# A change to a kernel

A Trainium2 kernel in raw Bass. Each change is traced through the code before it is run; then its result is given, and at the end why.

## The inputs

From the reference program:

~~~python
D_MODEL = 1024
BATCH = 1
SEQ = 256
DEPTH = 2
DEC_BATCH = 8
DEC_SEQ = 1
PAST_LEN = 2048
PAGE_SIZE = 128
RWKV_HEADS = 8
RWKV_HEAD_DIM = 64
RWKV_WIDTH = RWKV_HEADS * RWKV_HEAD_DIM
DECAY_LORA = 64
ICLR_LORA = 64
GATE_LORA = 128
GN_EPS = 64e-5
MLA_HEADS = 8
QK_NOPE_DIM = 64
QK_ROPE_DIM = 32
V_HEAD_DIM = 64
MLA_WIDTH = MLA_HEADS * V_HEAD_DIM
Q_LORA = 256
KV_LORA = 128
ROPE_THETA = 10000.0
MLA_SCALE = (QK_NOPE_DIM + QK_ROPE_DIM) ** -0.5
Q_BLOCK = 128
RWKV_PROJ = 3 * RWKV_WIDTH + DECAY_LORA + ICLR_LORA + GATE_LORA
MLA_PROJ = Q_LORA + KV_LORA + QK_ROPE_DIM
IN_PROJ = RWKV_PROJ + MLA_PROJ
MIX_WIDTH = RWKV_WIDTH + MLA_WIDTH
N_MEM = 256
MEM_HEADS = 4
MEM_HEAD_DIM = D_MODEL // MEM_HEADS
D_FF = 2816
RMS_EPS = 1e-6
kernel_name = 'hymba_rwkv7_mla_macaron_step'
~~~

The reference program's inputs, by name, type and shape:

~~~text
x_prompt: float32 [1, 256, 1024]
x_sample: float32 [8, 1, 1024]
cache_ckv: float32 [2, 160, 128, 128]
cache_krope: float32 [2, 160, 128, 32]
state_wkv: float32 [2, 8, 8, 64, 64]
state_shift: float32 [2, 8, 1792]
cache_mem_k: float32 [2, 8, 256, 4, 256]
cache_mem_v: float32 [2, 8, 256, 4, 256]
page_table: int32 [8, 16]
mem_prompt: float32 [1, 256, 1024]
norm_ffn1: float32 [2, 1024]
ffn1_w_gate: float32 [2, 1024, 2816]
ffn1_w_up: float32 [2, 1024, 2816]
ffn1_w_down: float32 [2, 2816, 1024]
norm_mix: float32 [2, 1024]
w_in: float32 [2, 1024, 2208]
shift_mu: float32 [2, 1792]
rwkv_w0: float32 [2, 512]
rwkv_w_up: float32 [2, 64, 512]
rwkv_a0: float32 [2, 512]
rwkv_a_up: float32 [2, 64, 512]
rwkv_g_up: float32 [2, 128, 512]
rwkv_k_k: float32 [2, 512]
rwkv_k_a: float32 [2, 512]
rwkv_r_k: float32 [2, 8, 64]
rwkv_gn_w: float32 [2, 512]
rwkv_gn_b: float32 [2, 512]
mla_q_norm: float32 [2, 256]
mla_w_uq: float32 [2, 256, 768]
mla_kv_norm: float32 [2, 128]
mla_w_uk: float32 [2, 128, 8, 64]
mla_w_uv: float32 [2, 128, 8, 64]
w_out: float32 [2, 1024, 1024]
norm_cross: float32 [2, 1024]
norm_mem: float32 [2, 1024]
mem_w_q: float32 [2, 1024, 1024]
mem_w_k: float32 [2, 1024, 1024]
mem_w_v: float32 [2, 1024, 1024]
mem_w_o: float32 [2, 1024, 1024]
norm_ffn2: float32 [2, 1024]
ffn2_w_gate: float32 [2, 1024, 2816]
ffn2_w_up: float32 [2, 1024, 2816]
ffn2_w_down: float32 [2, 2816, 1024]
norm_final: float32 [1024]
~~~

## The kernel

This version passes the check below. Parts that the changes do not touch are left out, as marked.

~~~python
from contextlib import ExitStack
import numpy as np
import concourse.bass as bass
from concourse import mybir
ALU = mybir.AluOpType
ACT = mybir.ActivationFunctionType
AX = mybir.AxisListType
F32 = mybir.dt.float32
I32 = mybir.dt.int32
P = 128
DEPTH, D, SEQ, NS = 2, 1024, 256, 8
NT = SEQ + NS
KD = D // P
FF = 2816
KF = FF // P
H, HD = 8, 64
NJ = H // 2
RW = 14
NOPE, ROPE, CL = 64, 32, 128
QT = 2
PAST, PAGE = 2048, 128
JS = PAST // P
REC = 2 * CL + ROPE
SLOTS = 4
CHUNK = 64
LEVELS = 6
MH, MD, NM = 4, 256, 256
MLA_SCALE = (NOPE + ROPE) ** -0.5
MEM_SCALE = MD ** -0.5
RMS_EPS, GN_EPS = 1e-6, 64e-5
DECAY_C = float(np.exp(-0.5))
NEG = -1e30
VEC = {}
for _name, _tiles in (("ffn1", 8), ("mix", 8), ("cross", 8), ("ffn2", 8), ("mem", 8), ("mu", 14), ("w0", 4),
                      ("a0", 4), ("k_k", 4), ("k_a", 4), ("r_k", 4), ("gn_w", 4), ("gn_b", 4), ("q_norm", 2),
                      ("kv_norm", 1)):
    VEC[_name] = (sum(t for _, t in VEC.values()), _tiles)
NV = sum(t for _, t in VEC.values())
CON = {}
for _name, _cols in (("ident", P), ("blk", P), ("rot", P), ("sel", 4 * P), ("cos", NT), ("sin", NT),
                     ("causal", P), ("pick", H), ("mk", 2 * CHUNK), ("mb", 2 * CHUNK), ("lvl", LEVELS * CHUNK), ("neg0", CHUNK), ("eye", CHUNK),
                     ("keep", SEQ)):
    CON[_name] = (sum(t for _, t in CON.values()), _cols)
NC_ = sum(t for _, t in CON.values())
SW = {}
for _name, _cols in (("uq_nope", QT * NJ * P), ("uq_rope", QT * 2 * P), ("uk", NJ * CL), ("uv", H * HD),
                     ("wa_up", H * HD), ("g_up", H * HD)):
    SW[_name] = (sum(t for _, t in SW.values()), _cols)
NSW = sum(t for _, t in SW.values())
C_IN, C_OUT, C_Q, C_MEMK, C_MEMV, C_O = 0, 9, 13, 17, 21, 25
# ... lines 51 to 56 stand in the diff
        self.name, self.sem, self.unit, self.where = name, sem, unit, where
        self.base, self.per = total
        self.count = {"before": 0, "layer": 0, "after": 0}
    def by(self, instruction, times=1):
        instruction.then_inc(self.sem, self.unit)
        self.count[self.where["phase"]] += times
    def grant(self, engine):
        engine.sem_inc(self.sem, self.unit)
        self.count["before"] += 1
    def at(self, k):
        phase = self.where["phase"]
        if phase == "before":
            return self.sem, self.unit * k
        if phase == "after":
            return self.sem, self.unit * (self.base + DEPTH * self.per + k)
        return self.sem, self.where["layer"] * (self.unit * self.per) + (k + self.base) * self.unit
class Milestone:
    def __init__(self, shared, place):
        self.shared, self.place = shared, place
    def by(self, instruction):
        self.shared.by(instruction)
        self.place = self.shared.count["layer"]
    def at(self, k):
        return self.shared.at(self.place)
MILESTONES = {
    "tensor_milestones": "ckv_turned qs_ready snew_ready stats_turned weights_turned sv_turned so_turned gn_mean bonus_ready gn_var "
                         "gate_up",
    "vector_milestones": "cq_ready ckv_ready kr_ready qs_out s_gaps s_weights s_picked kk_raw logw_ready sv_ready state_ready so_ready so_out "
                         "rkr_ready centred bonus_out memg_ready ms_less_max "
                         "ms_prob_ready",
    "scalar_milestones": "kk_squared decay_ready iclr_ready sv_decay sv_tok_ready s_shares gd_ready gn_squared gate_out ms_exp_ready",
}
MILESTONE_OF = {name: shared for shared, names in MILESTONES.items() for name in names.split()}
class Chain:
    def __init__(self, engine, done):
        self.engine, self.done = engine, done
    def __call__(self, instruction, signal=None):
        signal = signal or self.done
        signal.by(instruction)
        events = 1 if isinstance(signal, Milestone) else signal.count[signal.where["phase"]]
        self.engine.wait_ge(*signal.at(events))
class Region:
    def __init__(self, tensor, start, end):
        self.tensor, self.at, self.end = tensor, start, end
    def take(self, *dims, parts=P):
        n = int(np.prod(dims))
# ... lines 103 to 110 left out
def build(nc, t, totals):
# ... lines 112 to 114 left out
    def signal(name):
        if name in MILESTONE_OF:
            if name not in milestones:
                milestones[name] = Milestone(signal(MILESTONE_OF[name]), totals.get(name, 1))
            return milestones[name]
        if name not in signals:
            unit = 16 if "loaded" in name or "spread" in name or name == "stored" else 1
            signals[name] = Signal(name, ctx.enter_context(nc.semaphore(name)), totals.get(name, (0, 0)), where, unit)
        return signals[name]
    def sbuf(name, shape, dtype=F32):
        return ctx.enter_context(nc.sbuf_tensor(name, shape, dtype))
    with ctx:
        ctx.enter_context(nc.allow_non_contiguous_dma("small strided pieces"))
        bank = [ctx.enter_context(nc.psum_tensor(f"bank{i}", [P, 512], F32)) for i in range(8)]
# ... lines 129 to 184 left out
        ckv_tok = r.take(2, CL)
        stat = r.take(10, H)
        s_bias = r.take(NS)
        s_sum = r.take(NS)
        s_o = r.take(NS, CL)
# ... lines 190 to 195 left out
        s_pt = r.take(2, JS, H)
# ... lines 197 to 204 left out
        s_tok = r.take(CL, parts=NS)
# ... lines 206 to 283 left out
        def _(sp):
# ... lines 285 to 319 left out
            def blocks(layer):
                for n in range(C_BLOCKS):
                    if n == C_OUT + 1:
                        for b in range(2, NS):
                            sp.wait_ge(*signal("pv_ready").at(b - 1))
                            sp.sem_inc(signal("record_free").sem, 1)
                            for j in range(SP_PAGES):
                                load_page(layer, b, j)
                    sp.wait_ge(*(used(n - C_SLOTS) if n >= C_SLOTS else signal("cross_ready").at(0)))
                    signal(f"block_loaded{n % C_SLOTS}").by(
                        sp.dma_start(ring_c[:, n % C_SLOTS], t["blocks"][layer, n]))
            where["phase"] = "layer"
            with sp.Fori(0, DEPTH) as layer:
                where["layer"] = layer
                ffn(0, layer)
                blocks(layer)
                ffn(1, layer)
        @block.gpsimd
        def _(pool):
            chain = Chain(pool, signal("pool_step"))
            stored = signal("stored")
            where["phase"] = "before"
            signal("index_loaded").by(pool.dma_start(rows_idx[:], t["page_rows"]))
            signal("index_loaded").by(pool.dma_start(part_idx[:], t["page_part"]))
            page_rows = t["pages"].rearrange("l n p f -> (l n p) f")
            def gather(b):
                wait_apart(pool, signal("pv_ready").at(b - 1))
                for j in range(SP_PAGES, JS):
                    k = b * (JS - SP_PAGES) + j - SP_PAGES
                    at = bass.IndirectOffsetOnAxis(ap=rows_idx[:, k:k + 1], axis=0)
                    signal(f"rest_loaded{b % 2}").by(
                        pool.indirect_dma_start(record[b % 2][:, j, :], None, page_rows, at))
            where["phase"] = "layer"
            keep_register(pool)
            with pool.Fori(0, DEPTH) as layer:
                where["layer"] = layer
                wait_apart(pool, signal("mix_added").at(0),
                           signal("cross_added").at(0))
                signal("small_loaded").by(pool.dma_start(small[:], t["small"][layer]))
                signal("small_loaded").by(pool.dma_start(shift0[:], t["shift0"][layer]))
                wait_apart(pool, signal("ckv_ready").at(1),
                           signal("kr_ready").at(1))
                stored.by(pool.dma_start(t["o_ckv"][layer], ckv))
                stored.by(pool.dma_start(t["o_krope"][layer], kr[0:ROPE, :]))
                wait_apart(pool, signal("shifted").at(RW))
                stored.by(pool.dma_start(t["o_shift"][layer], shift_out))
                wait_apart(pool, signal("index_ready").at(0))
                signal("state_loaded").by(
                    pool.dma_start(S, t["state_wkv"][layer].rearrange("b h (a v) k -> (b h a) v k", a=2)))
                for b in range(2, 6):
                    gather(b)
                wait_apart(pool, signal("sv_tok_ready").at(1))
                signal("sv_spread").by(
                    pool.dma_start(vec_dram.rearrange("n b f -> (n b) f"), sv_tok[0:6 * NS, :]))
                wait_apart(pool, signal("sv_spread").at(1))
                for n in range(6):
                    src = vec_dram[n].rearrange("b (h k) -> (b h) k", h=H)
                    src = src.rearrange("p (o k) -> p o k", o=1).broadcast_to([NS * H, 2, HD])
                    signal("svb_loaded").by(pool.dma_start(svb[:, n, :], src))
                signal("svb_loaded").by(
                    pool.dma_start(svv, vec_dram[5].rearrange("b (g v) -> (b g) v", v=32)))
                for b in range(6, NS):
                    gather(b)
                wait_apart(pool, stored.at(3))
                wait_apart(pool, signal("state_ready").at(1))
                stored.by(pool.dma_start(t["o_wkv_s"][layer], S.rearrange("p a b -> p (a b)")))
                wait_apart(pool, signal("so_ready").at(1))
                signal("so_spread").by(
                    pool.dma_start(out_dram.rearrange("b (g v) -> (b g) v", v=32), so))
                wait_apart(pool, signal("so_spread").at(1))
                signal("so_loaded").by(pool.dma_start(so_tok[0:NS, :], out_dram))
                wait_apart(pool, stored.at(4))
                def compact(T):
                    return MB[T].rearrange("p o j a t -> p (o j) a t")[:, :, 0, :]
                def mask(ap):
                    return ap.rearrange("p (o n) -> p o n", o=1).broadcast_to([P, H, CHUNK])
                def keep_level(T, n):
                    signal("level_ready").by(
                        nc.gpsimd.tensor_tensor(Ml[T], compact(T), mask(c("lvl", LEVELS)[:, n, :]), ALU.mult))
                for T in range(2):
                    wait_apart(pool, signal("mb_out").at(T + 1))
                    keep_level(T, 1)
                    chain(nc.gpsimd.tensor_tensor(XT[T], compact(T), mask(c("lvl", LEVELS)[:, 0, :]), ALU.mult))
                    chain(nc.gpsimd.tensor_tensor(XT[T], XT[T], mask(c("eye")), ALU.add), signal("xt_begun"))
                for n in range(2, LEVELS):
                    for T in range(2):
                        wait_apart(pool, signal("y_ready").at(2 * (n - 2) + T + 1))
                        keep_level(T, n)
                wait_apart(pool, signal("z_out").at(4))
                stored.by(pool.dma_start(t["o_wkv"][layer], Z[4].rearrange("p (j v) -> p j v", j=NJ)))
                wait_apart(pool, stored.at(5))
                wait_apart(pool, signal("rwkv_mixed").at(NJ))
                signal("mem_loaded").by(pool.dma_start(memg, t["mem"]))
                def load_keys(b):
                    if b >= 2:
                        wait_apart(pool, signal("mem_k_used").at(b - 1))
                    signal(f"mem_k_loaded{b % 2}").by(
                        pool.dma_start(mem_k[:, b % 2, :], t["mem_k"][layer, b].rearrange("p a b -> p (a b)")))
                def load_values(b):
                    if b >= 2:
                        wait_apart(pool, signal("mem_v_used").at(b - 1))
                    signal(f"mem_v_loaded{b % 2}").by(
                        pool.dma_start(mem_v[:, b % 2, :], t["mem_v"][layer, b].rearrange("p a b -> p (a b)")))
                wait_apart(pool, signal("mix_added").at(KD))
                for b in range(2):
                    load_keys(b)
                    load_values(b)
                wait_apart(pool, signal("kt_out").at(KD))
                stored.by(pool.dma_start(t["o_mem_k"][layer], KT))
                for b in range(2, NS):
# ... lines 430 to 441 left out
        def _(pe):
# ... lines 443 to 483 left out
            def mixing():
# ... lines 485 to 516 left out
                uk = sw("uk", j=NJ, n=CL)
# ... lines 518 to 538 left out
            def attention():
# ... lines 540 to 582 left out
                            pe.wait_ge(*signal("wa_out").at(n - 1))
                        signal("wa_ready").by(mm(bank[6 + j % 2][:, 0:NT],
                                                 sw("wa_up")[64 * i:64 * i + 64, j * P:j * P + P],
                                                 lora[64 * i:64 * i + 64, :]))
                def turn_vectors():
                    pe.wait_ge(*signal("wa_out").at(8))
                    wait_apart(pe, signal("sv_ready").at(1))
                    for j in range(NJ):
                        last = tp(bank[7][0:6 * NS, j * P:j * P + P], sv[:, j, :, :].rearrange("p n b -> p (n b)"))
                    signal("sv_turned").by(last)
                def queries(b, what):
                    return what[:, :, b]
                def scores(b):
                    kv = record[b % 2]
                    wait_apart(pe, signal(f"past_loaded{b % 2}").at(JS + SP_PAGES * (b // 2)))
                    if b >= 2:
                        wait_apart(pe, signal(f"rest_loaded{b % 2}").at((JS - SP_PAGES) * (b // 2)))
                    if b:
                        wait_apart(pe, signal("s_exp_ready").at(b))
                    for g in range(4):
                        mm(bank[0][32 * g:32 * g + H, 0:512], queries(SEQ + b, qlat),
                           kv[:, 4 * g:4 * g + 4, 0:CL], True, False)
                    for q in range(4):
                        for g in range(4):
                            out = bank[0][32 * g:32 * g + H, 0:512].rearrange("p (j k) -> p j k", j=4)
                            last = mm(out[:, :, 32 * q:32 * q + 32], queries(b, qr_group[:, q]),
                                      kv[:, 4 * g:4 * g + 4, 2 * CL:REC], False, q == 3)
                    signal("s_ready").by(last)
                def turn(b):
                    wait_apart(pe, signal("s_exp_ready").at(b + 1))
                    if b:
                        wait_apart(pe, signal("pt_out").at(b))
                    for i in range(4):
                        last = tp(bank[2][:, i * P:i * P + P], s_prob[:, b % 2, i * P:i * P + P])
                    signal("pt_ready").by(last)
                def values(b):
                    kv = record[b % 2]
                    wait_apart(pe, signal("pt_out").at(b + 1))
                    if b:
                        wait_apart(pe, signal("o_rows").at(b))
                    for i in range(4):
                        for g in range(4):
                            last = mm(bank[4][32 * g:32 * g + H, 0:CL], s_pt[:, b % 2, 4 * i + g, :], kv[:, 4 * g + i, CL:2 * CL],
                                      i == 0, i == 3)
                    signal("pv_ready").by(last)
# ... lines 628 to 641 stand in the diff
                        key_norms()
                    if m == 1:
                        gates(0)
# ... lines 645 to 651 stand in the diff
                        signal("snew_ready").by(tp(bank[6][0:NS, 128:128 + CL], ckv[:, SEQ:NT]))
                wait_apart(pe, signal("s_exp_ready").at(NS))
                pe.wait_ge(*signal("pt_out").at(NS))
                tp(bank[2][0:NS, 0:P], s_bias)
                signal("stats_turned").by(tp(bank[2][0:NS, P:2 * P], s_sum))
                wait_apart(pe, signal("s_weights").at(1))
                signal("weights_turned").by(
                    tp(bank[2][:, 2 * P:2 * P + NS], s_wide.rearrange("p g r h -> p (g r h)"), NS))
                pe.wait_ge(*signal("s_picked").at(1))
                wait_apart(pe, signal("o_rows").at(NS))
                out = bank[0][:, 0:NS * H]
                nc.tensor.matmul(out, s_tok, s_fresh.rearrange("p b h -> p (b h)"), start=True, stop=False,
                                 skip_group_check=True)
                for b in range(NS):
                    last = nc.tensor.matmul(out[:, b * H:b * H + H], s_o[:, b, :], s_pick[:, b, :], start=False,
                                            stop=b == NS - 1, skip_group_check=True)
                signal("s_mixed").by(last)
            def rwkv():
                pe.wait_ge(*signal("omla_out").at(NJ))
                solve()
                chunks()
                wait_apart(pe, signal("so_loaded").at(1))
                wait_apart(pe, signal("rwkv_out").at(4))
                for j in range(NJ):
                    last = tp(bank[5][:, j * NS:j * NS + NS], so_tok[0:NS, j * P:j * P + P], NS)
                signal("so_turned").by(last)
                pe.wait_ge(*signal("so_out").at(1))
                pe.wait_ge(*signal("z_out").at(4))
                for j in range(NJ):
                    last = mm(bank[j][:, 0:NT], c("blk"), oT[:, j, :])
                signal("gn_mean").by(last)
                pe.wait_ge(*signal("rkr_ready").at(1))
                for j in range(NJ):
                    last = mm(bank[4 + j][:, 0:NT], c("blk"), e1[:, j, :])
                signal("bonus_ready").by(last)
                pe.wait_ge(*signal("gn_squared").at(1))
                pe.wait_ge(*signal("centred").at(1))
                for j in range(NJ):
                    last = mm(bank[j][:, 0:NT], c("blk"), e2[:, j, :])
                signal("gn_var").by(last)
                pe.wait_ge(*signal("bonus_out").at(1))
                pe.wait_ge(*signal("gd_ready").at(1))
                for j in range(NJ):
                    last = mm(bank[4 + j][:, 0:NT], sw("g_up")[:, j * P:j * P + P], wstat)
                signal("gate_up").by(last)
# ... lines 697 to 704 left out
            def solve():
# ... lines 706 to 717 left out
                def turn(T, kind, b):
                    src = (AR[:, :, 0, :], Bt, Kt, p[:, 8:12, :])[kind]
                    for j in range(NJ):
                        last = tp(bank[b][:, j * P:j * P + P], src[:, j, T * P:T * P + P])
                    signal("tok_turned").by(last)
# ... lines 723 to 729 left out
                turn(0, 0, 0)
                turn(0, 3, 1)
# ... lines 732 to 738 left out
                turn(1, 0, 6)
                turn(1, 3, 7)
                def between(n):
                    for i in range(2):
# ... lines 743 to 745 left out
                        if n < 3:
                            turn(n - 1, 1 + i, 6 + i)
# ... lines 748 to 858 left out
            def cross():
# ... lines 860 to 896 left out
                def scores(u):
                    qt, hp = units[u]
                    if u >= 2:
                        pe.wait_ge(*signal("m_exp_ready").at(u - 1))
                    for i in range(2):
                        for dt in range(2):
                            k = 2 * (2 * hp + i) + dt
                            last = mm(bank[4 + u % 2][:, i * NM:i * NM + NM], q[:, k, qt * P:qt * P + P], KT[:, k, :],
                                      dt == 0, dt == 1)
                    signal("m_score_ready").by(last)
                scores(0)
                scores(1)
                pe.wait_ge(*signal("ms_rows").at(4))
                for u in range(4):
                    if u + 2 < 4:
                        scores(u + 2)
# ... lines 913 to 986 left out
        def _(act):
            chain = Chain(act, signal("act_step"))
            def run(out, in_, func=ACT.Copy, done=None, **more):
                chain(nc.scalar.activation(out, in_, func, **more), signal(done) if done else None)
# ... lines 991 to 1005 left out
            def mixing():
# ... lines 1007 to 1014 left out
                            ACT.Square, "mla_sq_ready")
                        run(sq[:, QT, :], ckv, ACT.Square, "mla_sq_ready")
                    if n == 5:
                        root(rstd[:])
                        root(rstd[:])
                for j in range(NJ + 2):
                    act.wait_ge(*signal("q_ready").at(j + 1))
                    run(qn[:, j, :] if j < NJ else qr_raw[:, j - NJ, :], bank[j][:, 0:NT], done="q_out")
                for h in range(H):
                    act.wait_ge(*signal("qlat_ready").at(h + 1))
                    run(qlat[:, h, :], bank[h % 4][:, 0:NT], done="qlat_out")
                def exponentials(u):
                    act.wait_ge(*signal("score_max_ready").at(u + 1))
                    nh = UNITS[u][2]
                    n = 512 // nh
                    for i in range(nh):
                        row = prob[:, u % 2, i * n:i * n + n]
                        run(row, row, ACT.Exp, "exp_ready" if i == nh - 1 else None, scale=MLA_SCALE,
                            bias=stat[:, 2 * (u % 2), i:i + 1], accum_out=stat[:, 2 * (u % 2) + 1, i:i + 1])
                def turned(u):
                    act.wait_ge(*signal("prob_t_ready").at(u + 1))
                    run(prob_t[:, u % 3, :], bank[3][:, 0:512], done="prob_t_out")
                def latents(u):
                    qt, h0, nh = UNITS[u]
                    act.wait_ge(*signal("olat_ready").at(u + 1))
                    n = nh * P
                    run(olat[:, h0:h0 + nh, qt * P:qt * P + P],
                        bank[5][:, 0:n].rearrange("p (h q) -> p h q", h=nh), done="olat_out")
                run(lora[0:64, :], p[0:64, 12, :], ACT.Tanh, "lora_ready")
                run(lora[64:P, :], p[64:P, 12, :], ACT.Copy, "lora_ready")
                act.wait_ge(*signal("kk_raw").at(1))
                run(w2.rearrange("p a b -> p (a b)"), kk.rearrange("p a b -> p (a b)"), ACT.Square, "kk_squared")
                def gates():
                    for n in range(8):
                        act.wait_ge(*signal("wa_ready").at(n + 1))
                        run((w1 if n < NJ else iclr)[:, n % NJ, :], bank[6 + n % 2][:, 0:NT], done="wa_out")
                    for j in range(NJ):
                        run(w1[:, j, :], w1[:, j, :], ACT.Sigmoid, bias=v("w0", j),
                            done="decay_ready" if j == NJ - 1 else None)
                    for j in range(NJ):
                        run(iclr[:, j, :], iclr[:, j, :], ACT.Sigmoid, bias=v("a0", j),
                            done="iclr_ready" if j == NJ - 1 else None)
                def shares(b):
                    act.wait_ge(*signal("s_bias_ready").at(b + 1))
                    if b >= 2:
                        act.wait_ge(*signal("pt_ready").at(b - 1))
# ... lines 1061 to 1074 stand in the diff
                        gates()
                    if m == 2:
                        act.wait_ge(*signal("logw_ready").at(1))
                        run(sv[:, :, 1, :], logw[:, :, SEQ:NT], ACT.Exp, "sv_decay")
                        root(w2.rearrange("p a b -> p (a b)"))
                    if m == 4:
                        act.wait_ge(*signal("sv_turned").at(1))
                        run(sv_tok[0:6 * NS, :], bank[7][0:6 * NS, 0:512], done="sv_tok_ready")
                act.wait_ge(*signal("s_gaps").at(1))
                run(s_share.rearrange("p a h -> p (a h)"), s_share.rearrange("p a h -> p (a h)"), ACT.Exp, "s_shares")
                for j in range(NJ):
                    act.wait_ge(*signal("omla_ready").at(j + 1))
                    run(mixT[:, NJ + j, :], bank[j][:, 0:NT], done="omla_out")
            def rwkv():
                act.wait_ge(*signal("sample_out").at(1))
                act.wait_ge(*signal("stored").at(3))
                for T in range(2):
                    cols = slice(T * P, T * P + P)
                    act.wait_ge(*signal("decays").at(T + 1))
                    run(dex[:, :, cols], dex[:, :, cols], ACT.Exp)
                    run(dinv[:, :, cols], cum[:, :, cols], ACT.Exp, scale=-1.0)
                    run(din[:, :, cols], cum[:, :, cols], ACT.Exp, "decays_ready")
                turns = [(0, 0, 0), (0, 3, 1), (1, 0, 6), (1, 3, 7), (0, 1, 6), (0, 2, 7), (1, 1, 6), (1, 2, 7)]
                def tokens(first, n):
                    for e in range(first, first + n):
                        act.wait_ge(*signal("tok_turned").at(e + 1))
                        if e < 8:
                            T, kind, b = turns[e]
                            run(tok[T][:, kind, :], bank[b][:, 0:512], done="tok_out", scale=-1.0 if kind == 1 else 1.0)
                        else:
                            run(G[e - 8], bank[e - 2][:, 0:512], done="tok_out")
                tokens(0, 4)
                for n in range(1, LEVELS):
                    for T in range(2):
                        k = 2 * (n - 1) + T + 1
                        act.wait_ge(*signal("y_ready").at(k))
                        if n == 1:
                            act.wait_ge(*signal("tok_turned").at(4))
                        else:
                            act.wait_ge(*signal("xt_ready").at(k - 2))
                        run(Y[T], bank[3 * T][:, 0:512], done="y_out")
                    if n < 4:
                        tokens(2 * n + 2, 2)
                for T in range(2):
                    act.wait_ge(*signal("wt_ready").at(T + 1))
                    for cc in range(2):
# ... lines 1121 to 1204 left out
        def _(dve):
# ... lines 1206 to 1210 left out
            def ts(out, a, s1, op0, s2=None, op1=None, done=None):
                if op1 is None:
                    chain(nc.vector.tensor_scalar(out, a, s1, None, op0), out_of(done))
                else:
                    chain(nc.vector.tensor_scalar(out, a, s1, s2, op0, op1), out_of(done))
            def stt(out, a, s, b, op0, op1, done=None):
                chain(nc.vector.scalar_tensor_tensor(out=out, in0=a, scalar=s, in1=b, op0=op0, op1=op1), out_of(done))
            def copy(out, a, done=None):
                chain(nc.vector.tensor_copy(out, a), out_of(done))
            def largest(out, a, done=None):
                chain(nc.vector.tensor_reduce(out, a, AX.X, ALU.max), out_of(done))
# ... lines 1222 to 1235 left out
            def inverse_rms(out, sums, n, eps):
                ts(out, sums, 1.0 / n, ALU.mult, eps, ALU.add)
                root_of_inverse(out)
            def norm(n, gain, src, dst, done, width=NT, into=6, halves=True):
                dve.wait_ge(*signal("sumsq_ready").at(n))
                ts(rstd[:, 0:width], bank[into][:, 0:width], 1.0 / D, ALU.mult, RMS_EPS, ALU.add)
# ... lines 1242 to 1279 left out
            def mixing():
# ... lines 1281 to 1290 left out
                inverse_rms(rstd[:], bank[5][:, 0:NT], CL, RMS_EPS)
# ... lines 1292 to 1295 left out
                tt(kr, kr, diff, ALU.add, "kr_ready")
                for g in range(4):
                    copy(kr_group[32 * g:32 * g + 32, g, :], kr[32 * g:32 * g + 32, 0:SEQ])
                dve.wait_ge(*signal("small_loaded").at(2))
                for n, j in enumerate([12, 13] + list(range(12))):
                    dve.wait_ge(*signal("proj_out").at(5 + n))
                    src = ptmp[:, n % 2, :]
                    tt(diff[:, 0:SEQ], src[:, 0:SEQ], src[:, 1:SEQ + 1], ALU.subtract)
                    tt(diff[:, SEQ:NT], shift0[:, j, :], src[:, SEQ + 1:NT + 1], ALU.subtract)
                    stt(p[:, j, :], diff, v("mu", j), src[:, 1:NT + 1], ALU.mult, ALU.add)
                    copy(shift_out[:, j, :], src[:, SEQ:NT + 1], "shifted")
                dve.wait_ge(*signal("ckv_turned").at(1))
                copy(ckv_tok.rearrange("p a b -> p (a b)"), bank[6][:, 0:256])
                for g in range(2):
                    dve.wait_ge(*signal("rot_ready").at(g + 2))
                    tt(qr[:, g, :], qr_raw[:, g, :], c("cos"), ALU.mult)
                    tt(diff, bank[4 + g][:, 0:NT], c("sin"), ALU.mult)
                    tt(qr[:, g, :], qr[:, g, :], diff, ALU.add, "qr_ready")
                dve.wait_ge(*signal("qs_ready").at(1))
                for g in range(4):
                    rows = slice(32 * g, 32 * g + 32)
                    copy(qr_group[rows, g, :, :], bank[7][rows, 0:64].rearrange("p (h b) -> p h b", h=H),
                         "qs_out" if g == 3 else None)
                for j in range(NJ):
                    ts(kk[:, j, :], kc[:, j, :], v("k_k", j), ALU.mult, done="kk_raw" if j == NJ - 1 else None)
                def row_maxima(u):
                    qt, _, nh = UNITS[u]
                    n = (qt + 1) * P
                    pr = prob[:, u % 2, :].rearrange("p (h k) -> p h k", h=nh)
                    ps = bank[1][:, 0:512].rearrange("p (h k) -> p h k", h=nh)
                    dve.wait_ge(*signal("score_ready").at(u + 1))
                    if u >= 2:
                        dve.wait_ge(*signal("prob_t_ready").at(u - 1))
                    if qt:
                        copy(pr[:, :, 0:P], ps[:, :, 0:P])
                    tt(pr[:, :, n - P:n], ps[:, :, n - P:n], over(c("causal"), P, nh, P), ALU.add, "score_out")
                    largest(stat[:, 2 * (u % 2), 0:nh], pr)
                    ts(stat[:, 2 * (u % 2), 0:nh], stat[:, 2 * (u % 2), 0:nh], -MLA_SCALE, ALU.mult,
                       done="score_max_ready")
                def normalise(u):
                    qt, _, nh = UNITS[u]
                    n = (qt + 1) * P
                    pr = prob[:, u % 2, :].rearrange("p (h k) -> p h k", h=nh)
                    dve.wait_ge(*signal("exp_ready").at(u + 1))
                    total_of = stat[:, 2 * (u % 2) + 1, 0:nh]
# ... lines 1341 to 1365 stand in the diff
                        total(s_ext[:, SLOTS, :], s_new)
                        ts(s_ext[:, SLOTS, :], s_ext[:, SLOTS, :], -MLA_SCALE, ALU.mult)
                        copy(s_tok, bank[6][0:NS, 128:128 + CL])
                        chain(nc.vector.memset(s_total[:, SLOTS, :], 1.0))
                        clear(s_wide.rearrange("p g r h -> p (g r h)"))
                dve.wait_ge(*signal("stats_turned").at(1))
                copy(s_ext[:, 0:SLOTS, :], bank[2][0:NS, 0:P].rearrange("p (g r h) -> p g r h", g=4, r=4)[:, :, 0, :])
                copy(s_total[:, 0:SLOTS, :], bank[2][0:NS, P:2 * P].rearrange("p (g r h) -> p g r h", g=4, r=4)[:, :, 0, :])
                chain(nc.vector.tensor_reduce(s_best, s_ext.rearrange("p a h -> p h a"), AX.X, ALU.min))
                tt(s_share, over(s_best, NS, SLOTS + 1, H), s_ext, ALU.subtract, "s_gaps")
                dve.wait_ge(*signal("s_shares").at(1))
                tt(s_total, s_total, s_share, ALU.mult)
                total(s_best, s_total.rearrange("p a h -> p h a"))
                chain(nc.vector.reciprocal(s_best, s_best))
                tt(s_wide[:, :, 0, :], s_share[:, 0:SLOTS, :], over(s_best, NS, SLOTS, H), ALU.mult, "s_weights")
                tt(s_best, s_best, s_share[:, SLOTS, :], ALU.mult)
                tt(s_fresh, over(s_best, NS, NS, H), last_dim(ident[0:NS, 0:NS], NS, NS, H), ALU.mult)
                dve.wait_ge(*signal("weights_turned").at(1))
                tt(s_pick, over(c("pick"), P, NS, H), last_dim(bank[2][:, 2 * P:2 * P + NS], P, NS, H), ALU.mult,
                   "s_picked")
                dve.wait_ge(*signal("s_mixed").at(1))
                copy(olat[:, :, SEQ:NT], bank[0][:, 0:NS * H].rearrange("p (b h) -> p h b", b=NS), "sample_out")
            rr, kc, vv = p[:, 0:NJ, :], p[:, NJ:2 * NJ, :], p[:, 2 * NJ:3 * NJ, :]
            def prepare_rwkv(s):
                if s == 0:
                    for j in range(NJ):
                        dve.wait_ge(*signal("kk_norm").at(j + 1))
                        ts(w2[:, j, :], bank[6 + j % 2][:, 0:NT], 1e-24, ALU.max, done="kk_norm_out")
                if s < 2:
                    for j in range(2 * s, 2 * s + 2):
                        chain(nc.vector.reciprocal(w2[:, j, :], w2[:, j, :]),
                              signal("inverse_ready") if j == NJ - 1 else None)
                if s == 2:
                    dve.wait_ge(*signal("decay_ready").at(1))
                    ts(flat(logw), flat(w1), -DECAY_C, ALU.mult, done="logw_ready")
                    for j in range(NJ):
                        chain(nc.vector.tensor_tensor_scan(cum[:, j, :], c("keep"), logw[:, j, 0:SEQ], 0.0,
                                                           ALU.mult, ALU.add))
                if s == 3:
                    dve.wait_ge(*signal("root_ready").at(signal("inverse_ready").count["layer"]))
                    tt(flat(kk), flat(kk), flat(w2), ALU.mult)
                    dve.wait_ge(*signal("iclr_ready").at(1))
                    for j in range(NJ):
                        ts(w1[:, j, :], iclr[:, j, :], -1.0, ALU.add, v("k_a", j), ALU.mult)
                    stt(flat(kc), flat(w1), 1.0, flat(kc), ALU.add, ALU.mult)
                    tt(flat(iclr), flat(iclr), flat(kk), ALU.mult)
                    for n, src in ((2, kc), (3, kk), (4, iclr), (5, vv)):
                        copy(sv[:, :, n, :], src[:, :, SEQ:NT])
                    dve.wait_ge(*signal("sv_decay").at(1))
                    copy(sv[:, :, 0, :], rr[:, :, SEQ:NT], "sv_ready")
# ... lines 1416 to 1439 left out
            def rwkv():
# ... lines 1441 to 1487 left out
                for n in range(4):
# ... lines 1489 to 1494 left out
                    copy(U[T][rows, :], bank[3 * T][rows, 0:512], "u_out")
# ... lines 1496 to 1500 left out
                copy(oT[:, :, SEQ:NT], bank[5][:, 0:NJ * NS].rearrange("p (a b) -> p a b", a=NJ), "so_out")
                dve.wait_ge(*signal("rwkv_out").at(4))
                tt(flat(e1), flat(rr), flat(kc), ALU.mult)
                for j in range(NJ):
                    ts(e1[:, j, :], e1[:, j, :], v("r_k", j), ALU.mult, done="rkr_ready" if j == NJ - 1 else None)
# ... lines 1506 to 1514 left out
                for j in range(NJ):
                    ts(e2[:, j, :], bank[j][:, 0:NT], 1.0 / HD, ALU.mult, GN_EPS, ALU.add)
# ... lines 1517 to 1527 left out
            def cross():
# ... lines 1529 to 1536 left out
                for n in range(8):
                    dve.wait_ge(*signal("v_ready").at(n + 1))
                    copy(V[:, n % 2, (n // 2) * 256:(n // 2) * 256 + 256], bank[4 + n % 2][:, 0:256], "v_out")
                def row_maxima(u):
                    ps = bank[4 + u % 2][:, 0:512].rearrange("p (h k) -> p h k", h=2)
                    dve.wait_ge(*signal("m_score_ready").at(u + 1))
                    largest(m_st[:, 2 + u, 0:2], ps)
                    ts(m_st[:, 2 + u, 0:2], m_st[:, 2 + u, 0:2], -MEM_SCALE, ALU.mult, done="m_max_ready")
# ... lines 1545 to 1554 left out
                largest(m_st[:, 0, :], m_rows)
# ... lines 1556 to 1570 left out
            ts(rows_idx[:], rows_idx[:], P, ALU.mult)
# ... lines 1572 to 1580 left out
            with dve.Fori(0, DEPTH) as layer:
                where["layer"] = layer
                copy(vec[:], vectors[:, bass.ds(layer * NV, NV)])
# ... lines 1584 to 1587 left out
                ts(rows_idx[:], rows_idx[:], t["pages"].shape[1] * P, ALU.add, done="index_ready")
# ... lines 1589 to 1602 left out
        at, n = CON[name]
# ... lines 1604 to 1630 left out
def kernel(**inputs):
# ... lines 1632 to 1646 left out
    w_in = np.concatenate([w_in[:, :, q0:q0 + QT * P + CL]] + [w_in[:, :, q0 + QT * P + CL:]] * 4
# ... lines 1648 to 1655 left out
    uk = a["mla_w_uk"].transpose(0, 2, 3, 1).reshape(L, NJ, P, CL).transpose(0, 2, 1, 3)
# ... lines 1657 to 1700 left out
~~~

## The check

Each version is built for the chip and then run in the instruction-level simulator with its race detector on. The run must end, and the outputs must be finite and agree with the reference within bounds. A version can fail by a data race, a semaphore race, a deadlock, NaN or inf, wrong values, a read of memory that it has not written, or a refusal by the build. The simulator fills memory that was never written with NaN and refuses most reads of bytes that still belong to an earlier tile.

## Change 1, to the kernel above

~~~diff
--- before.py
+++ after.py
@@ -51,6 +51,7 @@
 C_BLOCKS = 29
 C_SLOTS = 2
 SP_PAGES = 8
+LAG = 7
 UNITS = [(0, 0, 4), (0, 4, 4)] + [(1, h, 2) for h in range(0, H, 2)]
 class Signal:
     def __init__(self, name, sem, total, where, unit):
@@ -628,14 +629,18 @@
                 units = len(UNITS)
                 pe.wait_ge(*signal("qs_out").at(1))
                 pe.wait_ge(*signal("qlat_out").at(H))
-                for m in range(NS):
-                    scores(m)
+                for m in range(NS + LAG):
+                    b = m - LAG
+                    if b >= 0:
+                        scores(b)
                     if m < units:
                         prompt_scores(m)
-                    turn(m)
+                    if b >= 0:
+                        turn(b)
                     if 0 < m <= units:
                         prompt_turn(m - 1)
-                    values(m)
+                    if b >= 0:
+                        values(b)
                     if 0 < m <= units:
                         prompt_values(m - 1)
                     if m == 0:
@@ -645,7 +650,7 @@
                         gates(1)
                     if m == 4:
                         turn_vectors()
-                    if m == 6:
+                    if b == 6:
                         new = bank[6][0:NS, 0:H * NS]
                         mm(new, ckv[:, SEQ:NT], qlat[:, :, SEQ:NT], True, False)
                         mm(new, kr[:, SEQ:NT], qr_group[:, 0], False, True)
@@ -1061,14 +1066,17 @@
                     run(s_prob[:, b % 2, :], bank[0][:, 0:512], ACT.Exp, "s_exp_ready", scale=MLA_SCALE,
                         bias=s_bias[:, b:b + 1], accum_out=s_sum[:, b:b + 1])
                 units = len(UNITS)
-                for m in range(NS):
-                    shares(m)
+                for m in range(NS + LAG):
+                    b = m - LAG
+                    if b >= 0:
+                        shares(b)
                     if 0 < m <= units:
                         turned(m - 1)
                     if m < units:
                         exponentials(m)
-                    act.wait_ge(*signal("pv_ready").at(m + 1))
-                    run(s_o[:, m, :], bank[4][:, 0:CL], done="o_rows")
+                    if b >= 0:
+                        act.wait_ge(*signal("pv_ready").at(b + 1))
+                        run(s_o[:, b, :], bank[4][:, 0:CL], done="o_rows")
                     if 0 < m <= units:
                         latents(m - 1)
                     if m == 1:
@@ -1341,25 +1349,28 @@
                     chain(nc.vector.reciprocal(total_of, total_of))
                     tt(pr, pr, last_dim(total_of, P, nh, n), ALU.mult, "prob_ready")
                 units = len(UNITS)
-                for m in range(NS):
-                    dve.wait_ge(*signal("s_ready").at(m + 1))
-                    largest(s_bias[:, m:m + 1], bank[0][:, 0:512])
-                    ts(s_bias[:, m:m + 1], s_bias[:, m:m + 1], -MLA_SCALE, ALU.mult, done="s_bias_ready")
+                for m in range(NS + LAG):
+                    b = m - LAG
+                    if b >= 0:
+                        dve.wait_ge(*signal("s_ready").at(b + 1))
+                        largest(s_bias[:, b:b + 1], bank[0][:, 0:512])
+                        ts(s_bias[:, b:b + 1], s_bias[:, b:b + 1], -MLA_SCALE, ALU.mult, done="s_bias_ready")
                     if m < units:
                         row_maxima(m)
-                    dve.wait_ge(*signal("pt_ready").at(m + 1))
-                    if m >= 2:
-                        dve.wait_ge(*signal("pv_ready").at(m - 1))
-                    copy(s_pt[:, m % 2, :, :].rearrange("p (i g) h -> p i g h", i=4),
-                         bank[2][:, 0:512].rearrange("p (i g r h) -> p i g r h", i=4, g=4, r=4)[:, :, :, 0, :],
-                         "pt_out")
+                    if b >= 0:
+                        dve.wait_ge(*signal("pt_ready").at(b + 1))
+                        if b >= 2:
+                            dve.wait_ge(*signal("pv_ready").at(b - 1))
+                        copy(s_pt[:, b % 2, :, :].rearrange("p (i g) h -> p i g h", i=4),
+                             bank[2][:, 0:512].rearrange("p (i g r h) -> p i g r h", i=4, g=4, r=4)[:, :, :, 0, :],
+                             "pt_out")
                     if m < units:
                         normalise(m)
                     prepare_rwkv(m)
-                    if m >= 5:
+                    if 5 <= m < 8:
                         for n in range(3 * m - 15, 3 * m - 12):
                             step_samples(n)
-                    if m == 6:
+                    if b == 6:
                         dve.wait_ge(*signal("snew_ready").at(1))
                         tt(s_new, bank[6][0:NS, 0:H * NS].rearrange("p (h b) -> p h b", h=H),
                            over(ident[0:NS, 0:NS], NS, H, NS), ALU.mult)
~~~

### Trace

1. The hunks, in order.
- Constants: `LAG = 7` is added; no buffer changes.
- PE loop: `for m in range(NS + LAG)`, 15 trips. `scores`, `turn` and `values` move to `b = m - LAG` (banks 0, 2, 4; `record`, `s_prob`, `s_pt`; semaphores `s_ready`, `pt_ready`, `pv_ready`).
- PE: the new-token scores in bank 6 move from `m == 6` to `b == 6`, which is m = 13.
- ACT loop: `shares`, the wait on `pv_ready` and the copy to `s_o` move to `b`.
- DVE loop: the row maximum into `s_bias` and the copy into `s_pt` move to `b`. `step_samples` is held to `5 <= m < 8`. The `s_new` part moves to `b == 6`.
- The sync and pool programs are not altered.

2. Loop trips. NS = 8 and LAG = 7, so m runs 0..14 and b runs -7..7. Sample attention b = 0 falls at m = 7, b = 3 at m = 10 and b = 7 at m = 14. `UNITS` has 2 + 6 = 8 entries, so prompt units 0..7 start at m = 0..7, and `0 < m <= units` closes unit 7 at m = 8. Every b and every unit is visited once, on all three engines.

3. Prompt work without sample work at m = 0..6. PE issues `prompt_scores(m)`, then `prompt_turn(m - 1)` and `prompt_values(m - 1)`. DVE runs `row_maxima(m)`, which waits on `score_ready` at m + 1, then `normalise(m)`, which waits on `exp_ready` at m + 1. ACT runs `turned(m - 1)`, then `exponentials(m)`, which waits on `score_max_ready` at m + 1. None of these printed waits names a sample semaphore. For m = 0: scores, maxima, exponentials, normalise, in that order. The PE function bodies are not printed; from the printed lines this part moves forward.

4. Side work at fixed m. ACT `gates()` stands just before `if m == 2`, and its deciding condition is the printed `if m == 1`. It takes `wa_ready` from PE `gates(0)` at m = 1 and `gates(1)`. DVE `prepare_rwkv(3)` ends with "sv_ready". PE `turn_vectors()` at m = 4 waits on `wa_out` at 8 and `sv_ready` at 1, then signals `sv_turned`. ACT at m = 4 waits on it and signals `sv_tok_ready`. All of this precedes m = 5 and needs no b.

5. Who still depends on `pv_ready`? It is incremented only in `values(b)`: count 1 is now reached at m = 7, count 2 at m = 8, count 4 at m = 10. Its waiters are ACT (`at(b + 1)`), DVE (`at(b - 1)` for b >= 2), the sync queue in `blocks`, and pool's `gather(b)` with `wait_apart(pool, signal("pv_ready").at(b - 1))`. ACT and DVE moved along with it. Sync waits before block `C_OUT + 1` = 10, after the nine input blocks 0..8 are issued, so the mixing projections are not held up by it.

6. Pool's order in the layer is: `state_loaded`, then `for b in range(2, 6): gather(b)`, then the wait on `sv_tok_ready`, then the `sv_spread` DMA, then the loop that loads `svb` and the DMA into `svv` (both `svb_loaded`), then `gather(6)` and `gather(7)`. A wait on pool holds everything behind it in pool's program. `gather(5)` waits on `pv_ready` at 4. So no `svb_loaded` DMA is issued before `values(3)` completes. Before the change that was at m = 3; after it, m = 10.

7. Who needs `svb`? DVE calls `step_samples(n)` under `5 <= m < 8`: n = 0, 1, 2 at m = 5; 3, 4, 5 at m = 6; 6, 7, 8 at m = 7. The body is in lines left out. What the printed lines do show is that `svb` holds the per-sample vectors r, decay, k, kk, iclr and v broadcast from `vec_dram`, and `svv` holds the value slice. `state_ready` and `so_ready` are DVE milestones for the state `S` and output `so`, which pool stores after them. The state update is the only printed consumer candidate, and all nine steps end by m = 7.

8. Could the steps run on data that arrives in time anyway? Follow pool by hand.
- `gather(2)` needs `pv_ready` 1, from `values(0)` at m = 7 on PE. It waits on `pt_out` at 1, which DVE gives in trip m = 7.
- `gather(3)` needs `pv_ready` 2, from `values(1)` at m = 8, which waits on `pt_out` at 2, given by DVE in trip m = 8.
- `gather(4)` and `gather(5)` need DVE trips m = 9 and m = 10.

DVE must therefore have left trip m = 7, with all nine steps behind it, before pool can reach the `svb` loads.

9. The cycle. DVE at m = 5, or at the latest m = 7, needs `svb_loaded` inside `step_samples`. Pool sits in `gather(2)` (DVE stopped at m = 5) and cannot issue it. PE runs ahead to m = 7 at most and stops in `scores`/`turn`/`values`, or earlier on prompt probabilities that DVE has not normalised. ACT waits for maxima that DVE has not written. DVE → `svb_loaded` → pool → `pv_ready` → PE → `pt_out` → DVE. Nothing outside the ring increments any of these.

10. Is the wait on `svb_loaded` certain, as the body is left out? `svb` is written by DMA on the pool queue, and a DMA's data is landed only when its completion semaphore has reached the full count, as the Trainium skill's DMA page states. The first kernel passes a race detector, so its read of `svb` must be ordered behind these DMAs, either directly or through something later than them. Either ordering point lies beyond pool's `gather(5)`. Had there been no wait, the result would be a race or unwritten bytes, but that does not fit the passing version.

11. Remaining places. `s_pt` reuse keeps its guard, `pv_ready` at b - 1. Bank 0 is guarded by `s_exp_ready` at b, bank 2 by `pt_out` at b, bank 4 by `o_rows` at b. The first use of bank 0 stays behind `qlat_out` at H. Bank 6 at m = 13 is written after `gates` and the key norms are done, and DVE takes it through `snew_ready` at b == 6 on both sides. Record slots keep their counts for `past_loaded` and `rest_loaded`. Operand shapes are unchanged, and no memory is added. `prepare_rwkv(m)` with m = 8..14 meets no printed branch.

12. Weighing. The lag itself is consistent across PE, ACT and DVE. The fault is the unmoved pool program: the `svb` loads stand behind `gather(5)`, now tied to m = 10, while `step_samples` still starts at m = 5. This is met in layer 0 on every schedule. The forecast is a deadlock, with DVE stopped in `step_samples` and pool in `gather(2)`.

Verdict before the run: it deadlocks (chance of passing: 3 in 100).

### Result

The version deadlocked.

~~~text
DeadlockException: Deadlock detected!
simulate(): machine quiescent with 7 timeline(s) still parked — deadlock:
  Core 0: PE waits for ACT, ACT waits for DVE, DVE waits for PL, PL waits for PE.
  The program has branches, so an instruction said to be still to come may never run.
  Core 0: PE is stuck at I-2139 (RegisterAlu, just before kernel.py:271): s_exp_ready (Sem191) is 0 and must be >= 1. ACT I-4985 (Activation, kernel.py:995) would add 1, but ACT is stuck at it; 7 more instructions would add to it.
  Core 0: ACT is stuck at I-4985 (Activation, kernel.py:995): s_bias_ready (Sem238) is 0 and must be >= 1. DVE I-6483 (TensorScalarPtr, kernel.py:1221) would add 1, but comes 16 instructions after I-7801, where DVE is stuck; 7 more instructions would add to it.
  Core 0: DVE is stuck at I-7801 (FusedRegOps, just before kernel.py:1218): svb_loaded (Sem136) is 0 and must be >= 112. PL I-1225 (DMACopy, kernel.py:379) would add 16, but comes 76 instructions after I-1103, where PL is stuck; 6 more instructions would add to it.
  Core 0: PL is stuck at I-1103 (RegisterAlu, just before kernel.py:352): pv_ready (Sem116) is 0 and must be >= 1. PE I-2161 (Matmult, kernel.py:269) would add 1, but comes 21 instructions after I-2139, where PE is stuck; 7 more instructions would add to it.
  Core 0: SP is stuck at I-393 (EventSemaphore, just before kernel.py:296): pv_ready (Sem116) is 0 and must be >= 1. PE I-2161 (Matmult, kernel.py:269) would add 1, but comes 21 instructions after I-2139, where PE is stuck; 7 more instructions would add to it.
~~~

## Trying a fix

Step 9 found this ring. In the message DVE waits for `svb_loaded` (0, must be 112, seven DMAs of 16), pool for `pv_ready` 1 in `gather(2)`, PE for `s_exp_ready`, ACT for `s_bias_ready`. The repair must issue the `svb` loads ahead of every gather.

~~~diff
--- before.py
+++ after.py
@@ -368,6 +368,4 @@
                 signal("state_loaded").by(
                     pool.dma_start(S, t["state_wkv"][layer].rearrange("b h (a v) k -> (b h a) v k", a=2)))
-                for b in range(2, 6):
-                    gather(b)
                 wait_apart(pool, signal("sv_tok_ready").at(1))
                 signal("sv_spread").by(
@@ -380,5 +378,5 @@
                 signal("svb_loaded").by(
                     pool.dma_start(svv, vec_dram[5].rearrange("b (g v) -> (b g) v", v=32)))
-                for b in range(6, NS):
+                for b in range(2, NS):
                     gather(b)
                 wait_apart(pool, stored.at(3))
~~~

Pool now needs only `sv_tok_ready`, given at m = 4, to issue all seven `svb_loaded` DMAs, so DVE can pass m = 5 to 7. The gathers keep their order, their `pv_ready` guards and their total; their first wait is met at m = 7, and none is needed before `scores(2)` at m = 9. The remaining risk is a fault hidden by the deadlock, in memory shared with late sample work. Chance of passing: 85 in 100.

The patched version passed the check.

The run confirms that the `svb` loads no longer stand behind a `pv_ready` wait; it was in the simulator, not on a chip. The patch cures the fault and keeps the lag; gathers 2 to 5 now queue behind `sv_spread`. "Pool now needs only `sv_tok_ready`" is too narrow: `sv_spread` and earlier waits stand there too. "must issue" is too strong: `step_samples` at `5 <= b < 8` looks like another place, untested.

## Why change 1 failed

The deciding rule comes from the code and the message: a wait in an engine's program holds back what it issues later. In the first kernel the early gathers' waits were met at m = 0 to 3, before the sample steps began at m = 5; that timing protected the same pool lines. A chip would hang too. The Trainium skill's page on debugging hangs lists an unsatisfiable set of semaphore waits as a cause.

The trace in hindsight. Steps 6 to 9 decided it, by listing pool's order against the shifted trips. Step 2 miscounts: `range(0, H, 2)` gives four entries, so `UNITS` has 2 + 4 = 6. Units 0 to 5 start at m = 0 to 5, and unit 5 closes at m = 6. Step 3 is therefore wrong for m = 6, where no new unit starts. The ring does not turn on this. ACT reached `shares(0)` at m = 7, so it had finished `exponentials(5)`, which needs `row_maxima(5)`. `s_bias_ready` is still 0, so DVE stopped in trip m = 5 or 6, after `row_maxima(5)`; the printed lines do not settle which. Steps 7 and 10 inferred the consumer and its wait from the unprinted body of `step_samples`; the message settles the wait, while its placing inside `step_samples` remains likely. Step 4 rested partly on left-out bodies. The trace named no second fault, and the patched version passed without showing one.

To carry over. When a loop's work is delayed by some trips on several engines, list every unmoved queue that waits on the delayed signal, and check that nothing issued behind such a wait is needed by work that must run before that signal is given.
